# A change to a kernel

A Trainium2 kernel in raw Bass. Each change is traced through the code before it is run; then its result is given, and at the end why.

## The inputs

From the reference program:

~~~python
D_MODEL = 1024
BATCH = 1
SEQ = 256
DEPTH = 2
RET_HEAD_DIM = 128
RET_WIDTH = D_MODEL // 2
RET_HEADS = RET_WIDTH // RET_HEAD_DIM
HGRN_HEAD_DIM = 128
HGRN_WIDTH = D_MODEL - RET_WIDTH
HGRN_HEADS = HGRN_WIDTH // HGRN_HEAD_DIM
MIX_WIDTH = RET_WIDTH + HGRN_WIDTH
IN_WIDTHS = [RET_WIDTH] * 4 + [HGRN_WIDTH] * 5
IN_COLS = sum(IN_WIDTHS)
RET_CHUNK = 128
HGRN_CHUNK = 64
ROPE_BASE = 10000.0
N_EXPERTS = 16
CAPACITY_FACTOR = 2
EXPERT_FF = 1024
NORM_EPS = 1e-6
GRID_W = 64
CTX_LEN = 256
N_MIXERS = 2
N_POOL_GROUPS = 4
POOL_WINDOWS = (2, 4, 8, 16)
POOL_GROUP_DIM = D_MODEL // N_POOL_GROUPS
HEAD_DIM = 128
N_Q_HEADS = D_MODEL // HEAD_DIM
N_KV_HEADS = 2
Q_PER_KV = N_Q_HEADS // N_KV_HEADS
QKV_DIM = (N_Q_HEADS + 2 * N_KV_HEADS) * HEAD_DIM
ROPE_THETA = 10000.0
Q_BLOCK = 128
D_FF = 4 * D_MODEL
N_MOD = 6
EPS = 1e-6
N_POOL_LAYERS = (DEPTH + 1) // 2
N_ATTN_LAYERS = DEPTH // 2
_drawn_inputs = setup_inputs
def setup_inputs(seed=0):
    out = dict(first_inputs(seed))
    for name, value in second_inputs(seed + 1).items():
        if name != "x":
            out[name + "_2"] = value
    return out
def setup_inputs(seed=0):
    import zlib
    import numpy as np
    out = dict(_drawn_inputs(seed))
    spreads = {}
    factors = {'ret_norm_g': 3.622,
     'hgrn_norm_g': 3.33,
     'lower_bounds': 7.72,
     'norm2_g': 2.814,
     'final_norm_g': 2.946,
     'g_mix_pre_2': 3.313,
     'g_mlp_post_2': 2.847,
     'g_q_2': 8.0,
     'g_k_2': 8.0,
     'g_mix_post_2': 5.041,
     'pool_scale_2': 2.768}
    for name, (base, spread) in spreads.items():
        noise = np.random.default_rng([zlib.crc32(name.encode()), seed]).standard_normal(out[name].shape)
        drawn = base * np.exp(spread * noise) if base else spread * noise
        out[name] = __import__('jax').numpy.asarray(drawn.astype(out[name].dtype))
    for name, factor in factors.items():
        out[name] = (out[name] * factor).astype(out[name].dtype)
    return out
~~~

## The kernel

This version passes the check below. Parts that the changes do not touch are left out, as marked.

~~~python
import itertools
from contextlib import ExitStack
import numpy as np
import concourse.bass as bass
from concourse import mybir
ALU = mybir.AluOpType
ACT = mybir.ActivationFunctionType
F32 = mybir.dt.float32
F32R = mybir.dt.float32r
BF16 = mybir.dt.bfloat16
U8 = mybir.dt.uint8
U32 = mybir.dt.uint32
AX = mybir.AxisListType
P = 128
D = 1024
KC = D // P
S = 256
NT = S // P
# ... lines 19 to 22 left out
NEXP = 16
CAP = 2 * S // NEXP
# ... lines 25 to 29 left out
HEAD_SCALE = float(P) ** -0.5
WINDOWS = (2, 4, 8, 16)
GRID_W = 64
SLOT = 4096
RING1 = 6
RING2 = 4
LEVELS = (1, 2, 4, 8, 16, 32, 64)
# ... lines 37 to 46 left out
for _name, _w in (("ident", P), ("cos", NT * P), ("sin", NT * P), ("decay", H4 * 3 * P),
                  ("sel", 2), ("token", NT), ("delta", NEXP)):
    CONSTS[_name] = (_n, _n + _w)
    _n += _w
NCONST = _n
RQ, RK, RV, RG, HQ, HFF, HFB, HI, HG = range(9)
PROJECTIONS = (RQ, RK, HFF, HFB, HQ, RV, HI, RG, HG)
# ... lines 54 to 58 left out
NGROUP = NEXP // GROUP
# ... lines 60 to 67 left out
def build_program(nc, x, cols, w_in, w_out, w_router, w_gate, w_up, w_down, final_g, ctx_x, w_ada,
                  w_pool, pool_scale, w_qkv, g_qk, w_o, w_mlp_in, w_mlp_out, consts, masks,
# ... lines 70 to 73 left out
    def place(name, shape, dtype=F32, where=None):
        size = int(np.prod(shape[1:])) * (1 if dtype == U8 else 2 if dtype == BF16 else 4)
        offset = at[0] if where is None else here[where]
        here[name] = offset
        if where is None:
            at[0] += (size + 31) // 32 * 32
        return nc.alloc_sbuf_tensor_at(name, list(shape), dtype, offset=offset)
    ring = place("ring", [P, RING1, SLOT])
    ring_end = at[0]
    ident_all = place("consts_sb", [P, NCONST])
    col = place("cols_sb", [P, NCOLS])
    mods = place("mods", [P, DEPTH, NMOD * KC, 2])
    mod_gain = place("mod_gain", [P, DEPTH, 2, 2, KC])
    cT = place("silu_c", [P, KC, 32])
# ... lines 88 to 93 stand in the diff
    zeros = place("zeros", [P, P], BF16)
    mask = place("mask_sb", [P, len(LEVELS), P], U8)
    h = place("h", [P, NT, D])
    h_at = here["h"]
    first_at = at[0]
    xs = place("xs", [P, NT, D])
    xT = place("xT", [P, KC, S])
# ... lines 101 to 115 left out
    AD = place("hgrn_diag", [P, 2 * H4, P])
# ... lines 117 to 123 left out
    wr = place("router_sb", [P, KC, NEXP])
    logit = place("logit", [P, NT, NEXP])
    aff = place("affinity", [P, NT, NEXP])
    rstats = place("router_stat", [P, NT, 4])
    affT = place("affinityT", [NEXP, 2, S])
    top = place("top_gate", [NEXP, CAP])
    topi = place("top_index", [NEXP, CAP], U32)
    topf = place("top_index_f", [NEXP, CAP])
    spread = place("spread", [NEXP, 2, NEXP, CAP])
    onehot = place("onehot", [P, NT, NEXP * CAP])
# ... lines 134 to 158 left out
    cdiffT = place("ctx_diffT", [P, KC, S], where="xT")
    cxT = place("ctx_xT", [P, KC, S], where="xT")
# ... lines 161 to 208 left out
    xs_high = place("xs_high", [P, NT, KC, P], F32R, where="xs")
    xT_low = place("xT_low", [P, KC, S], F32R, where="xT")
    hidden_plan = {0: (0,), 1: (1,), 2: (2, 3)}
    output_plan = {0: (0, 1), 1: (2, 3)}
    def quarter(q):
        return slice(q * SLOT // 4, (q + 1) * SLOT // 4)
    psum = [es.enter_context(nc.psum_tensor(f"bank{i}", [P, 512], F32)) for i in range(8)]
    sems = {}
    def S_(name):
        if name not in sems:
            sems[name] = es.enter_context(nc.semaphore(name))
        return sems[name]
    landed = [S_(f"landed{i}") for i in range(RING1 + 2)]
    weights_used = S_("weights_used")
# ... lines 223 to 227 left out
    def K(name):
        a, b = CONSTS[name]
        return ident_all[:, a:b]
    ident = K("ident")
    items, free_at, count = {}, {}, [0, [0] * (RING1 + 2), [0] * (RING1 + 2)]
    def item(name, slot, dmas):
        count[1][slot] += 16 * dmas
        items[name] = (slot, count[0], count[1][slot])
        free_at[name] = count[2][slot]
# ... lines 237 to 250 stand in the diff
        for n in range(2):
            item(("w_out", layer, n), (c, a)[n], 1)
        count[2][4:6] = [count[0]] * 2
        for n, slot in zip(ADA_LATE[layer][0:2], (b, d)):
            item(("late", layer, n), slot, 1)
        slots = itertools.chain(MOE_SLOTS, itertools.cycle(MOE_SLOTS[2:]))
        for e in range(NEXP):
            for n in (0, 2):
                for part, slot in enumerate(sorted(itertools.islice(slots, 2))):
                    item(("moe", layer, e, n + part), slot, 1)
            for n in (4, 5):
                item(("moe", layer, e, n), next(slots), 1)
            if e in CTX_MID[layer]:
                item(("ctx", CTX_MID[layer][e]), next(slots), 1)
            for n in LATE_AFTER[layer].get(e, ()):
                item(("late", layer, n), next(slots), 1)
    order2 = sorted(range(RING2), key=lambda slot: count[2][slot])
    assert count[2][order2[1]] < count[0] - 1 and count[2][order2[2]] < count[0]
    n2 = 0
    for layer in range(DEPTH):
        for name in ([("mix2", layer, n) for n in range(1 if layer == 0 else 5)]
                     + [("mlp", layer, n) for n in range(16)]):
            item(name, order2[n2 % 4], 1)
            n2 += 1
    def wait_landed(pe, name):
        slot, _, value = items[name]
        pe.wait_ge(landed[slot], value)
        return slot_of(slot)
    def slot_of(slot):
        return ring[:, slot, :] if slot < RING1 else extra[:, slot - RING1, :]
    def pair_of(low, high):
        return ring[:, low:high + 1:high - low, :] if low < RING1 else extra[:, :, :]
# ... lines 283 to 295 left out
    def fill_and_release(ins, name, item_name):
        where_is[name] = (where_is[name][0], weights_used, items[item_name][1] + 1)
        ins.then_inc(weights_used, 1)
    def full(eng, name):
        bank, sem, value = where_is[name]
        eng.wait_ge(sem, value)
        return psum[bank]
    def freed(eng, name):
        eng.wait_ge(*read_by[name])
    def free(ins, name):
        ins.then_inc(bank_free[where_is[name][0]], 1)
    def split_item(l, j):
        whole = len(PROJECTIONS)
        return items[("mix", l, j) if j < whole else ("w_out", l, j - whole)]
    def split_half(l, j, half):
        slot, part = split_item(l, j)[0], slice(half * SLOT // 2, (half + 1) * SLOT // 2)
        return (ring[:, slot, part], w_high[:, (SPLITS * l + j) % 2, part],
                w_low[:, slot, part])
    class InTurn:
# ... lines 315 to 324 left out
        def then_inc(self, sem, n, value=None):
            self.ins.then_inc(sem, n)
            self.totals[id(sem)] = self.totals.get(id(sem), 0) + n
            self.mine = (sem, value or self.totals[id(sem)])
        def tick(self, _=None):
            self.then_inc(self.step, 1)
        def free(self, _, name):
            self.then_inc(read_by[name][0], 1, read_by[name][1])
    def low_half(subtract, eng, l, j, half):
# ... lines 334 to 345 stand in the diff
        ap = [[int(np.prod(x.shape[1:])), P], [step, 2], [2 * m, H4 * S // (2 * m)],
              [1, m] if wide else [0, m]]
        return bass.AP(x[:, :, :].tensor, first, ap)
    def in_place(x, m):
        return view(x, m, 0, m)
    def by_half(x, m):
        return view(x, m, 0, H4 * S + m)
    per_item = 16
    mlp_base = [items[("mlp", l, 0)][1] for l in range(DEPTH)]
# ... lines 355 to 357 left out
    def _(pe):
        mm, turn = nc.tensor.matmul, nc.tensor.transpose
        turned = [None]
        def transposes(tag, src, ready, first=4):
            for t in range(NT):
                ready(t)
                for b in range(4):
                    bank = (first + b) % 8
                    ps = take(pe, (tag, b), bank) if t == 0 else psum[bank]
                    for c in (2 * b, 2 * b + 1):
                        at_ = (c % 2) * S + t * P
                        ins = turn(ps[:, at_:at_ + P], src(t)[:, c * P:(c + 1) * P], ident)
# ... lines 370 to 387 left out
        def ada_item(layer, l_item, n, tag):
            w = wait_landed(pe, l_item).rearrange("p (c n) -> p c n", c=KC)
            if n == 0 and layer == 0:
# ... lines 391 to 398 left out
        def ada_columns(layer, n, tag, pieces):
            freed(pe, ("ada", layer, n))
# ... lines 401 to 408 left out
        pe.wait_ge(S_("consts"), 16)
        pe.wait_ge(S_("ones_ready"), 1)
        for l in range(DEPTH):
            transposes(("x1", l), lambda t: xs[:, t, :], xs_ready)
            proj_bank = [0]
            def take_proj(name, readers=1):
                b = proj_bank[0]
                proj_bank[0] = (b + 1) % 4
# ... lines 417 to 424 stand in the diff
                slot = split_item(l, j)[0]
                return [w.rearrange("p (c n) -> p c n", c=KC)
                        for w in (w_high[:, (SPLITS * l + j) % 2, :], w_low[:, slot, :])]
            def rows_times(ps, t, j, conversion):
                wh, wl = split_parts(j)
                for c in range(KC):
                    wait_split(j, c, conversion)
                    ins = product(ps[:, :], (xs_high[:, t, c, :], xT_low[:, c, t * P:(t + 1) * P]),
                                  (wh[:, c, :], wl[:, c, :]), c == 0, c == KC - 1)
                return ins
            def project_rows(n, kind, t):
                it = ("mix", l, n)
# ... lines 437 to 443 left out
            def project_features(n, kind):
                it = ("mix", l, n)
                wh, wl = split_parts(n)
                for pair in range(2):
                    name = ("proj", l, kind, pair)
                    ps = take_proj(name)
                    for head in (2 * pair, 2 * pair + 1):
                        part = slice(head * P, (head + 1) * P)
                        for c in range(KC):
                            wait_split(n, c)
                            ins = product(ps[:, (head % 2) * S:(head % 2 + 1) * S],
                                          (wh[:, c, part], wl[:, c, part]),
                                          (xs_high[:, :, c, :], xT_low[:, c, :]),
# ... lines 457 to 496 left out
            def hgrn_level(lv):
                pe.wait_ge(S_("level_ready"), len(WIDTHS) * l + lv + 1)
                kd, qd = kdec[:, lv % 2, :, :], (qeven, qodd)[lv % 2]
                for i in range(2):
                    name = ("level", l, lv, i)
                    ps = take(pe, name, 4 + i)
                    for j in range(H4):
                        if WIDTHS[lv] < P:
                            head, key, query = 2 * i + j // 2, j % 2, j % 2
                        else:
                            head, key, query = j, i, 1 - i
# ... lines 508 to 643 left out
            def gate_and_up(e):
# ... lines 645 to 650 left out
                for n in (0, 2):
# ... lines 652 to 662 left out
                    if n == 0:
                        ins.then_inc(weights_used, 2)
                ins.then_inc(weights_used, 2)
# ... lines 666 to 673 left out
            def down(e):
# ... lines 675 to 681 left out
                for n in range(2):
# ... lines 683 to 697 left out
                    else:
                        ins.then_inc(weights_used, 1)
# ... lines 700 to 873 left out
        def mlp(l):
# ... lines 875 to 882 left out
            with pe.Fori(0, 4) as i:
                for b in range(2):
                    pe.wait_ge(S_("w_split"), 16 * i + (64 * l + 4 * b + 4))
                    wh, wl = parts(b, KC)
                    for j in range(4):
# ... lines 888 to 896 left out
                        else:
                            ins.then_inc(weights_used, 1)
                for b in range(2):
# ... lines 900 to 902 left out
                    for t in range(tiles):
                        for half in range(2):
# ... lines 905 to 912 left out
                            if (t, half) == (tiles - 1, 1):
                                ins.then_inc(weights_used, 1)
# ... lines 915 to 991 left out
        ps = take(pe, "kT", 4)
# ... lines 993 to 1059 left out
    def _(act):
        turn = InTurn(act, "act_step")
        raw = nc.scalar.activation
        f, step, free = turn(raw), turn.tick, turn.free
        seen = {}
        def expect(name, k=1):
            seen[name] = seen.get(name, 0) + k
            act.wait_ge(S_(name), seen[name])
        def norm_stats(tiles, ready, src, junk, width=D, first=0):
            for t in range(tiles):
                ready(t)
                step(f(junk(t), src(t), ACT.Square, accum_out=ssq[:, first + t:first + t + 1]))
            cols_ = slice(first, first + tiles)
            f(std[:, cols_], ssq[:, cols_], ACT.Sqrt, bias=eps[:, :],
              scale=1.0 / width).then_inc(S_("std_ready"), 1)
        def odd_chunks(tag, out, gain, shift=None):
            for b in (1, 3):
                ps = full(act, (tag, b))
                for c in (2 * b, 2 * b + 1):
                    kw = {} if shift is None else {"bias": shift(c)}
                    at_ = (c % 2) * S
                    ins = f(out(c), ps[:, at_:at_ + S], ACT.Identity, scale=gain(c), **kw)
# ... lines 1082 to 1113 stand in the diff
            f(lb[:, 2, :, :], lb[:, 2, :, :], ACT.Exp).then_inc(S_("lower_exp"), 1)
            for i, name in enumerate(("c", "c_ctx")):
                f(cT[:, :, i], C(name), ACT.Silu).then_inc(S_("silu_c_ready"), 1)
        def x_tile_ready(l):
            def ready(t):
                if l == 0:
# ... lines 1120 to 1124 left out
        for l in range(DEPTH):
# ... lines 1126 to 1129 left out
            high_chunks(("x1", l), lambda c: C("norm1_g", KC * l + c))
# ... lines 1131 to 1135 left out
            for d, kind in enumerate((HFF, HFB)):
                if (l, d) == (1, 0):
                    act.wait_ge(S_("ctx_saved"), 32)
                for pair in range(2):
                    name = ("proj", l, kind, pair)
                    ps = full(act, name)
                    part = slice(2 * pair, 2 * pair + 2)
                    z = ps[:, :].rearrange("p (a t) -> p a t", a=2)
                    step(f(hf[:, 1 - d, part, :], z, ACT.Sigmoid))
                    free(f(hk[:, d, part, :], z, ACT.Sigmoid, scale=-1.0), name)
                high_item(l, 4 + d)
                if l == 0 and d == 0:
                    expect("lower_ready")
                for head in range(H4):
                    step(f(hf[:, 1 - d, head, :], hf[:, 1 - d, head, :], ACT.Identity,
                           scale=lb[:, 1, l, head:head + 1], bias=lb[:, 0, l, head:head + 1]))
                    ins = f(hk[:, d, head, :], hk[:, d, head, :], ACT.Identity,
                            scale=lb[:, 2, l, head:head + 1])
# ... lines 1154 to 1168 left out
            for t in range(2):
                name = ("same", l, t)
                ps = full(act, name)
                free(f(AD[:, 4 * t:4 * t + 4, :], ps[:, :].rearrange("p (a t) -> p a t", a=4),
# ... lines 1173 to 1180 left out
            for kind in PROJECTIONS:
# ... lines 1182 to 1199 left out
                if kind == HG:
# ... lines 1201 to 1209 left out
                    f(std[:, 0:NT], ssq[:, 0:NT], ACT.Sqrt, bias=eps[:, :],
                      scale=1.0 / W4).then_inc(S_("std_ready"), 1)
                    expect("ret_sum_ready")
                    f(rstat[:, 1, :, :], rstat[:, 0, :, :], ACT.Sqrt, bias=eps[:, :],
                      scale=1.0 / P).then_inc(S_("ret_std_ready"), 1)
# ... lines 1215 to 1228 left out
            for t in range(NT):
                ins = f(logit[:, t, :], ps[:, t * NEXP:(t + 1) * NEXP], ACT.Exp,
# ... lines 1231 to 1235 left out
            def ctx_stats(src):
                for t in range(NT):
                    step(f(cxn[:, t, :], src[:, t, :], ACT.Square,
                           accum_out=ssq[:, 2 + t:3 + t]))
                f(std[:, 2:4], ssq[:, 2:4], ACT.Sqrt, bias=eps[:, :],
                  scale=1.0 / D).then_inc(S_("std_ready"), 1)
# ... lines 1242 to 1250 left out
            def ctx_step(e):
# ... lines 1252 to 1263 left out
                elif (l, e) == (0, 5):
                    expect("ctx_x_ready", NT)
# ... lines 1266 to 1280 left out
                elif (l, e) == (1, 12):
                    expect("ctx_x_ready", NT)
# ... lines 1283 to 1285 left out
                elif (l, e) == (1, 14):
# ... lines 1287 to 1290 left out
                        step(f(cksq[:, t, :], ps[:, 0:NKV * P], ACT.Square))
                        free(f(cv[:, t, :], ps[:, NKV * P:2 * NKV * P], ACT.Copy), name)
                    expect("ctx_k_sum_ready")
                    f(ckst[:, 1, :], ckst[:, 0, :], ACT.Sqrt, bias=eps[:, :],
                      scale=1.0 / P).then_inc(S_("ctx_k_std_ready"), 1)
            for e in range(NEXP):
                g, i = divmod(e, GROUP)
# ... lines 1298 to 1303 stand in the diff
                        ps = full(act, name)
                        free(f(GT[:, 2 * part:2 * part + 2, :],
                               ps[:, :].rearrange("p (a t) -> p a t", a=2), ACT.Copy), name)
                    if part == 0:
                        name = ("ht", l, e)
                        ps = full(act, name)
                        free(f(hidT[:, :, :], ps[:, 0:S].rearrange("p (a b) -> p a b", a=2),
# ... lines 1311 to 1325 left out
        def next_rows(t):
            expect("x4_ready")
# ... lines 1328 to 1330 left out
        def post_norm(first, tiles=NT, ready=lambda t: expect("ys_ready")):
            norm_stats(tiles, ready, lambda t: ys[:, first + t, :],
                       lambda t: xs2[:, first + t, :], first=first)
        def bank_stats(t, names):
            for half, name in enumerate(names):
                ps = full(act, name)
                cell = (2 + t, t)[half]
                sem, value = read_by[name]
                f(xs2[:, t, half * 512:(half + 1) * 512], ps[:, :], ACT.Square,
                  accum_out=ssq[:, cell:cell + 1]).then_inc(sem, 1, value - 1)
                if half == 0:
                    step(f(std[:, cell:cell + 1], ssq[:, cell:cell + 1], ACT.Identity,
                           bias=eps[:, :], scale=1.0 / D))
            f(std[:, t:t + 1], ssq[:, t:t + 1], ACT.Sqrt, bias=std[:, 2 + t:3 + t],
              scale=1.0 / D).then_inc(S_("std_ready"), 1)
        def odd_modulated(t):
            name = ("xa", t, 1)
            ps = full(act, name)
            for c in range(4):
                ins = f(xT2[:, 4 + c, t * P:(t + 1) * P], ps[:, c * P:(c + 1) * P], ACT.Identity,
                        scale=mod_gain[:, 1, 0, 0, 4 + c:5 + c], bias=mods[:, 1, 4 + c, 0:1])
# ... lines 1352 to 1354 left out
        def mlp_high(l, i, n, quarters, used=None):
            slot, number, value = items[("mlp", l, n % 4)]
            shift = n // 4
            if 0 in quarters:
                act.wait_ge(landed[slot], per_item * (i + shift) + value)
                act.wait_ge(weights_used, used or 4 * (i + shift) + (number - 1))
            for q in quarters:
                raw(w_high[:, n % 2, quarter(q)], ring[:, slot, quarter(q)],
                    ACT.Copy).then_inc(S_("w_high_ready"), 1)
        def first_high(l):
            mlp_high(l, 0, 0, range(4), items[("mix2", l, 0)][1])
        def mlp(l):
            T, base_h, base_i = S, hid_done[l], mlp_base[l]
            def relus(i, b, units):
                for j in units:
                    if j < 3:
                        act.wait_ge(S_("hidden_full"), 6 * i + (24 * l + 3 * b + j + 1))
                    else:
                        act.wait_ge(weights_used, 4 * i + (base_i + b + 1))
# ... lines 1374 to 1388 left out
        def high_modulated(tag, l):
            for b in (1, 3):
                ps = full(act, (tag, b))
                for c in (2 * b, 2 * b + 1):
                    at_ = (c % 2) * S
                    step(f(x_full[:, c, :], ps[:, at_:at_ + S], ACT.Identity,
                           scale=mod_gain[:, l, 1, 0, c:c + 1],
# ... lines 1396 to 1415 left out
        for t in range(NT):
# ... lines 1417 to 1426 left out
            f(qst[:, 1, heads], qst[:, 0, heads], ACT.Sqrt, bias=eps[:, :],
              scale=1.0 / P).then_inc(S_("q_std_ready"), 1)
# ... lines 1429 to 1434 left out
            f(kst[:, 1, heads], kst[:, 0, heads], ACT.Sqrt, bias=eps[:, :],
              scale=1.0 / P).then_inc(S_("k_std_ready"), 1)
# ... lines 1437 to 1441 left out
        def exponentials(u):
            expect("score_max_ready")
            name = ("s", u)
            ps = full(act, name)
            free(f(pr[:, u % 2, :], ps[:, :], ACT.Exp, bias=soft[:, u % 4, 1:2],
                   scale=HEAD_SCALE, accum_out=soft[:, u % 4, 2:3]), name)
# ... lines 1448 to 1469 left out
    def _(dve):
        turn = InTurn(dve, "dve_step")
        tick, step, free = turn.tick, turn.tick, turn.free
        v = nc.vector
        tt, ts, stt = turn(v.tensor_tensor), turn(v.tensor_scalar), turn(v.scalar_tensor_tensor)
# ... lines 1475 to 1478 left out
        def expect(name, k=1):
            seen[name] = seen.get(name, 0) + k
            dve.wait_ge(S_(name), seen[name])
        def normalise(tiles, src, out, signal, first=0):
            expect("std_ready")
            step(reciprocal(rinv[:, first:first + tiles], std[:, first:first + tiles]))
            for t in range(tiles):
                ts(out(t), src(t), rinv[:, first + t:first + t + 1], None,
# ... lines 1487 to 1491 left out
        def even_chunks(tag, out, gain, shift=None):
            for b in (0, 2):
                ps = full(dve, (tag, b))
                for c in (2 * b, 2 * b + 1):
                    at_ = (c % 2) * S
                    if shift is None:
                        ins = ts(out(c), ps[:, at_:at_ + S], gain(c), None, ALU.mult)
                    else:
                        ins = ts(out(c), ps[:, at_:at_ + S], gain(c), shift(c), ALU.mult,
                                 ALU.add)
                    if c % 2 == 0:
                        tick(ins)
# ... lines 1504 to 1523 stand in the diff
            low = C("lower").rearrange("p (l h) -> p l h", l=DEPTH)
            step(tt(lb[:, 0, 0, :], low[:, 0, :], low[:, 1, :], ALU.max))
            tt(lb[:, 2, :, :], low, lb[:, 0, 0:1, :].broadcast_to([P, DEPTH, H4]),
               ALU.subtract).then_inc(S_("lower_shifted"), 1)
            expect("lower_exp")
            step(tt(lb[:, 0, 0, :], lb[:, 2, 0, :], lb[:, 2, 1, :], ALU.add))
# ... lines 1530 to 1533 left out
            tick(tt(lb[:, 0, 0, :], lb[:, 1, 0, :], lb[:, 1, 0, :], ALU.subtract))
            step(tt(lb[:, 0, 1, :], lb[:, 0, 1, :], lb[:, 1, 0, :], ALU.subtract))
            step(ts(lb[:, 1, :, :], lb[:, 0, :, :], -1.0, 1.0, ALU.mult, ALU.add))
            ts(lb[:, 2, :, :], lb[:, 1, :, :], HEAD_SCALE, None,
               ALU.mult).then_inc(S_("lower_ready"), 1)
            dve.wait_ge(S_("masks"), 16)
            copy(mask[:, :, :].rearrange("p a b -> p (a b)"),
                 AD[:, :, :].rearrange("p a b -> p (a b)")[:, 0:len(LEVELS) * P]).then_inc(
                S_("masks_ready"), 1)
        dve.wait_ge(S_("x_landed"), 16)
        for l in range(DEPTH):
# ... lines 1545 to 1550 left out
            if l == 0:
                dve.wait_ge(S_("cols"), 16)
            def second_half(b):
                if b == 1:
                    low_half(tt, dve, l, 0, 1)
            split_chunks(("x1", l), lambda c: C("norm1_g", KC * l + c), second_half)
# ... lines 1557 to 1563 stand in the diff
                for t in range(NT):
                    name = ("proj", l, kind, t)
                    ps = full(dve, name)
                    rows_ = ps[:, :].rearrange("p (h d) -> p h d", h=H4)
                    halves = ps[:, :].rearrange("p (h b d) -> p h b d", h=H4, b=2)
                    tick(tt(rope_t[:, 0, :].rearrange("p (h d) -> p h d", h=H4), rows_,
                            cos[:, t, :].unsqueeze(1).broadcast_to([P, H4, P]), ALU.mult))
                    for b in range(2):
                        ins = tt(rope_t[:, 1, :].rearrange("p (h b d) -> p h b d", h=H4, b=2)
                                 [:, :, b, :], halves[:, :, 1 - b, :],
                                 sin[:, t, b, :].unsqueeze(1).broadcast_to([P, H4, 64]), ALU.mult)
                        if b == 0:
                            tick(ins)
# ... lines 1577 to 1581 left out
            expect("forget_ready", 2)
# ... lines 1583 to 1586 left out
            for head in range(H4):
                name = ("ret_s", l, head)
                ps = full(dve, name)
                tick(tt(RS_[:, 0, head, :], ps[:, 0:S], decay[:, head, P:3 * P], ALU.mult))
                free(tt(RS_[:, 1, head, :], ps[:, S:2 * S], decay[:, head, 0:2 * P], ALU.mult),
                     name)
            def prepare(lv):
                m, qd = WIDTHS[lv], (qeven, qodd)[lv % 2]
                kd = view(kdec, m, (lv % 2) * H4 * S, m)
                if m == 1:
                    tick(copy(kd, by_half(hk, m)))
                else:
                    tick(tt(kd, by_half(hk, m), by_half(hx, m), ALU.mult))
                tt(in_place(qd, m), in_place(hq, m), by_half(hf, m),
                   ALU.mult).then_inc(S_("level_ready"), 1)
            def widen(lv):
# ... lines 1603 to 1608 left out
                if m == 1:
                    tick(memset(view(hx, m, m, H4 * S - m), 1.0))
                    tick(copy(split(after)[:, :, 0, :], late))
                    tick(copy(split(before)[:, :, 1, :], early))
                else:
                    tick(tt(split(after)[:, :, 0, :], split(after)[:, :, 0, :],
                            late.broadcast_to(shape), ALU.mult))
                    tick(tt(split(before)[:, :, 1, :], split(before)[:, :, 1, :],
                            early.broadcast_to(shape), ALU.mult))
                tick(tt(by_half(hf, m), by_half(hf, m), view(hf, m, m, H4 * S - 1, False),
                        ALU.mult))
            def merge(lv):
                for i in range(2):
                    name = ("level", l, lv, i)
                    ps = full(dve, name)
                    free(copy_where(AD[:, 4 * i:4 * i + 4, :],
# ... lines 1625 to 1843 left out
            for e in range(NEXP):
# ... lines 1845 to 1847 left out
                dve.wait_ge(S_("silu_g_ready"), l * NEXP + e + 1)
# ... lines 1849 to 1918 left out
        def mlp_low(l, i, n, quarters):
            slot = items[("mlp", l, n % 4)][0]
            for q in quarters:
                dve.wait_ge(S_("w_high_ready"), 16 * i + (64 * l + 4 * n + q + 1))
                nc.vector.tensor_tensor(w_low[:, slot, quarter(q)], ring[:, slot, quarter(q)],
                                        w_high[:, n % 2, quarter(q)].bitcast(F32),
                                        ALU.subtract).then_inc(S_("w_split"), 1)
        def first_low(l):
            mlp_low(l, 0, 0, range(4))
        def mlp(l, tag):
# ... lines 1929 to 1931 left out
            def squares(i, b, units):
                if 0 in units:
                    dve.wait_ge(weights_used, 4 * i + (base_i - 1 + b))
                for j in units:
# ... lines 1936 to 1942 left out
                    vector.tensor_tensor(h_low[:, b, j, 0:T], q,
                                         h_high[:, b, j, 0:T].bitcast(F32),
                                         ALU.subtract).then_inc(S_("hidden_ready"), 1)
            def sums(i, b, some, halves=(0, 1)):
                for t in some:
                    for half in halves:
                        k = (b * tiles + t) * 2 + half
                        if (t, half) == (tiles - 1, 1):
                            dve.wait_ge(weights_used, 4 * i + (base_i + 3 + b))
# ... lines 1952 to 2057 left out
        ps = full(dve, "kT")
# ... lines 2059 to 2092 left out
    def _(pool):
# ... lines 2094 to 2097 left out
        g.memset(eps[:, :], EPS).then_inc(S_("scattered"), 1)
        g.memset(cT[:, :, :], 0.0).then_inc(S_("ones_ready"), 1)
        for l in range(DEPTH):
# ... lines 2101 to 2103 left out
            pool.wait_ge(weights_used, items[("moe", l, 0, 1)][1] + 1)
# ... lines 2105 to 2144 left out
        tt = turn(g.tensor_tensor)
        def diagonal(l, which, s, post):
            at_ = (3 * which + 2) * KC
            tt(gate_col[:, :], mods[:, l, at_:at_ + KC, s], C(post, KC * l, KC), ALU.mult)
            turn.tick()
# ... lines 2150 to 2152 left out
        def split_odd_banks(tag):
            for b in (1, 3):
                freed(pool, (tag, b))
                part = slice(2 * b, 2 * b + 2)
                ins = tt(x_low[:, part, :], x_full[:, part, :], x_high[:, part, :].bitcast(F32),
                         ALU.subtract)
                if b == 1:
                    turn.tick()
# ... lines 2161 to 2165 left out
        slot, _, value = items[("mix2", 0, 0)]
        pool.wait_ge(landed[slot], value)
        w = ring[:, slot, 0:2048].rearrange("p (g k e) -> p g k e", g=4, k=2)
        scale = rows[:, 2, :].rearrange("p (g e) -> p g e", g=4)
        for k in range(2):
            ins = tt(w[:, :, k, :], w[:, :, k, :], scale, ALU.mult)
            if k == 0:
                turn.tick()
# ... lines 2174 to 2190 left out
    def _(sp):
        sp.dma_start(h[:, :, :], x.rearrange("(t p) d -> p t d", p=P)).then_inc(
            S_("x_landed"), 16)
        def load(name, sources, view):
            slot = items[name][0]
            if free_at[name]:
                sp.wait_ge(weights_used, free_at[name])
            for out_, src in zip(view(slot_of(slot)), sources):
                sp.dma_start(out_, src).then_inc(landed[slot], 16)
        def chunked(w):
# ... lines 2201 to 2206 stand in the diff
            def early(name):
                what, _, n = name
                if what == "mix":
                    kind = PROJECTIONS[n]
# ... lines 2211 to 2217 stand in the diff
                early(name)
            def late(n):
                load(("late", l, n), chunked(w_ada[l, :, n * 512:(n + 1) * 512]), eight)
            for n in ADA_LATE[l][0:2]:
                late(n)
            def load_ctx(what):
                if what == "pool":
                    load(("ctx", what), [w_pool.rearrange("g (k p) e -> p (g k) e", p=P)],
                         lambda s_: [s_[:, 0:2048].rearrange("p (c e) -> p c e", c=8)])
                elif what == "kv":
                    load(("ctx", what), chunked(w_qkv[:, 1024:1536]), eight)
                elif what % 2 == 0:
                    at_ = what // 2 * 512
                    load(("ctx", what), chunked(w_mlp_in[0, :, at_:at_ + 512]), eight)
                else:
                    at_ = what // 2 * 512
                    load(("ctx", what), chunked(w_mlp_out[0, at_:at_ + 512, :]), four)
            full(sp, ("hgrn_o", l, NT - 1))
            sp.wait_ge(S_("ret_sum_ready"), l + 1)
            for e in range(NEXP):
                for n in range(6):
                    if n < 4:
                        src = (w_gate, w_up)[n % 2][l, e, :, :].rearrange(
                            "(p a k) f -> a p (k f)", p=P, a=2)[n // 2]
                        load(("moe", l, e, n), [src], lambda s_: [s_])
                    else:
                        src = w_down[l, e, :, :].rearrange("(p a k) d -> a p (k d)", p=P,
                                                           a=2)[n - 4]
                        load(("moe", l, e, n), [src], lambda s_: [s_])
# ... lines 2247 to 2250 left out
        for l in range(DEPTH):
            if l == 0:
                load(("mix2", 0, 0), [w_pool.rearrange("g (k p) e -> p (g k) e", p=P)],
                     lambda s_: [s_[:, 0:2048].rearrange("p (c e) -> p c e", c=8)])
            else:
                for n in range(3):
                    load(("mix2", 1, n), chunked(w_qkv[:, n * 512:(n + 1) * 512]), eight)
                for n in range(2):
                    load(("mix2", 1, 3 + n), chunked(w_o[:, n * 512:(n + 1) * 512]), eight)
            with sp.Fori(0, 4) as i:
                for n in range(4):
                    slot, number, _ = items[("mlp", l, n)]
                    sp.wait_ge(weights_used, 4 * i + (number - RING2 + 1))
                    if n < 2:
                        src = w_mlp_in[l, :, bass.ds(i * 1024 + n * 512, 512)]
                        sp.dma_start(eight(ring[:, slot, :])[0],
                                     src.rearrange("(c p) n -> p c n", p=P)).then_inc(
                            landed[slot], 16)
                    else:
                        src = w_mlp_out[l, bass.ds(i * 1024 + (n - 2) * 512, 512), :]
                        sp.dma_start(four(ring[:, slot, :])[0],
                                     src.rearrange("(c p) n -> p c n", p=P)).then_inc(
                            landed[slot], 16)
        for t in range(NT):
            sp.wait_ge(S_("x4_ready"), X4_TOTAL - NT + t + 1)
            sp.dma_start(out[t * P:(t + 1) * P, :], x4[:, t, :]).then_inc(S_("stored"), 16)
        sp.wait_ge(S_("stored"), 16 * NT)
# ... lines 2278 to 2280 left out
def shape_constants():
    f = np.float32
    tok = np.arange(S)
    half = P // 2
# ... lines 2285 to 2300 left out
    consts = np.concatenate([np.eye(P), by_tile(cos), by_tile(sin), decay.reshape(P, -1), sel,
# ... lines 2302 to 2304 left out
    masks = np.stack([(s // (2 * m) == u // (2 * m)) & (s // m != u // m) for m in LEVELS],
                     1).astype(f)
    masks = masks.reshape(P, -1)
# ... lines 2308 to 2322 left out
def kernel(**inputs):
# ... lines 2324 to 2334 left out
    consts, masks, bands, rope2 = shape_constants()
# ... lines 2336 to 2353 left out
~~~

## The check

Each version is built for the chip and then run in the instruction-level simulator with its race detector on. The run must end, and the outputs must be finite and agree with the reference within bounds. A version can fail by a data race, a semaphore race, a deadlock, NaN or inf, wrong values, a read of memory that it has not written, or a refusal by the build. The simulator fills memory that was never written with NaN and refuses most reads of bytes that still belong to an earlier tile. The race detector takes semaphore waits and drains, with what follows from them, as order. Queue order serves between TensorE's matmuls and transposes, except in the row-tile case below; on another engine it does not order a compute instruction's write after an earlier compute instruction's read, whatever the distance. It also counts as data races, when nothing orders them, two engines on one PSUM bank and 32-partition quadrant, reads included; two matmuls from different row tiles of one tiling mode into one bank and quadrant; and two Pool instructions in which different Q7 cores both read or both write the same 16 partitions, the cores being counted from each operand's start partition. A wait on an engine's compute instruction covers its earlier compute instructions. Most reads of SBUF or PSUM bytes last written under another tensor's name are refused, padding included.

## Change 1, to the kernel above

~~~diff
--- before.py
+++ after.py
@@ -88,6 +88,7 @@
     ones = place("ones", [P, P])
     lb = place("lower_bound", [P, 3, DEPTH, H4])
     eps = place("eps", [P, 1])
+    spare = place("spare", [P, 1])
     ssq = place("ssq", [P, 4])
     std = place("std", [P, 4])
     rinv = place("rinv", [P, 4])
@@ -237,14 +238,13 @@
         count[0] += 1
         count[2][slot] = count[0]
     for layer in range(DEPTH):
-        a, c = sorted((0, 1), key=lambda slot: count[2][slot])
-        b, d = sorted((2, 3), key=lambda slot: count[2][slot])
+        a, b, c, d = sorted(range(4), key=lambda slot: count[2][slot])
         early = 0
         for n, kind in enumerate(PROJECTIONS):
             if (kind, 0) in EARLY_AFTER[layer]:
                 item(("ada", layer, early), d, 1)
                 early += 1
-            item(("mix", layer, n), (a, b, c, d, a, b, c, a, b)[n], 1)
+            item(("mix", layer, n), (a, b, c, d, a, b, c, a, b)[n], 2 if n == 0 else 1)
             if (kind, 1) in EARLY_AFTER[layer]:
                 item(("ada", layer, early), d, 1)
                 early += 1
@@ -334,12 +334,6 @@
         eng.wait_ge(S_("mix_high_ready"), 2 * (SPLITS * l + j) + half + 1)
         whole, high, low = split_half(l, j, half)
         subtract(low, whole, high.bitcast(F32), ALU.subtract).then_inc(S_("mix_low_ready"), 1)
-    def low_chunks(subtract, b):
-        part = slice(2 * b, 2 * b + 2)
-        high = xs_high[:, :, part, :].bitcast(F32).rearrange("p t c n -> p c t n")
-        return subtract(xT_low[:, part, :].rearrange("p c (t n) -> p c t n", t=NT),
-                        xT[:, part, :].rearrange("p c (t n) -> p c t n", t=NT), high,
-                        ALU.subtract)
     FORWARD, BACKWARD = 1, 0
     WIDTHS = LEVELS + (P,)
     def view(x, m, first, step, wide=True):
@@ -417,8 +411,7 @@
                 return take(pe, name, b, readers)
             def wait_split(j, c, conversion=None):
                 if conversion is not None and c % 2 == 0:
-                    b = c // 2
-                    pe.wait_ge(S_("mix_x_split"), 8 * l + 4 * conversion + b + 1)
+                    freed(pe, ((("x1", "mix")[conversion], l), c // 2))
                 if c % 4 == 0:
                     pe.wait_ge(S_("mix_low_ready"), 2 * (SPLITS * l + j) + c // 4 + 1)
             def split_parts(j):
@@ -1082,32 +1075,32 @@
                     if c % 2 == 0:
                         step(ins)
                 free(ins, (tag, b))
+        def root_table():
+            step(f(spare[:, :], eps[:, :], ACT.Sqrt))
         def high_chunks(tag, gain):
-            for b in (1, 3):
+            for b in range(4):
                 ps = full(act, (tag, b))
                 for c in (2 * b, 2 * b + 1):
                     at_ = (c % 2) * S
-                    step(f(xT[:, c, :], ps[:, at_:at_ + S], ACT.Identity, scale=gain(c)))
                     ins = f(xs_high[:, :, c, :],
                             ps[:, at_:at_ + S].rearrange("p (t n) -> p t n", t=NT),
                             ACT.Identity, scale=gain(c))
                     if c % 2 == 0:
                         step(ins)
-                free(ins, (tag, b))
+                ins.then_inc(S_("mix_x_high"), 1)
         def high_item(l, j):
             slot, _, value = split_item(l, j)
             before = split_item(l, j - 2)[1] + 1 if j >= 2 else items[("mix", l, 0)][1]
             if before:
                 act.wait_ge(weights_used, before)
-            act.wait_ge(landed[slot], value)
             for half in range(2):
+                act.wait_ge(landed[slot], value - 16 * (1 - half) if j == 0 else value)
                 whole, high, _ = split_half(l, j, half)
                 f(high, whole, ACT.Copy).then_inc(S_("mix_high_ready"), 1)
         act.dma_start(col[:, :], cols).then_inc(S_("cols"), 16)
-        act.dma_start(ident_all[:, :], consts).then_inc(S_("consts"), 16)
-        act.dma_start(AD[:, :, :].rearrange("p a b -> p (a b)")[:, 0:len(LEVELS) * P],
-                      masks).then_inc(S_("masks"), 16)
+        act.dma_start(ident_all[:, 0:P], consts[:, 0:P]).then_inc(S_("consts"), 16)
         act.wait_ge(S_("ones_ready"), 1)
+        root_table()
         act.wait_ge(S_("cols"), 16)
         def exp_and_silu():
             expect("lower_shifted")
@@ -1298,6 +1291,8 @@
                 ctx_step(e)
                 ps = full(act, ("gu", l, e))
                 f(silu_g[:, :], ps[:, 0:256], ACT.Silu).then_inc(S_("silu_g_ready"), 1)
+                if e == NEXP - 1:
+                    root_table()
                 for part in range(2):
                     if i == 1:
                         name = ("gt", l, g, part)
@@ -1504,20 +1499,16 @@
                 free(ins, (tag, b))
         def split_chunks(tag, gain, after=lambda b: None):
             for b in range(4):
-                if b % 2 == 0:
-                    ps = full(dve, (tag, b))
-                    for c in (2 * b, 2 * b + 1):
-                        at_ = (c % 2) * S
-                        tick(ts(xT[:, c, :], ps[:, at_:at_ + S], gain(c), None, ALU.mult))
-                        ins = ts(xs_high[:, :, c, :],
-                                 ps[:, at_:at_ + S].rearrange("p (t n) -> p t n", t=NT),
-                                 gain(c), None, ALU.mult)
-                        if c % 2 == 0:
-                            tick(ins)
-                    free(ins, (tag, b))
-                else:
-                    freed(dve, (tag, b))
-                low_chunks(tt, b).then_inc(S_("mix_x_split"), 1)
+                expect("mix_x_high")
+                ps = full(dve, (tag, b))
+                for c in (2 * b, 2 * b + 1):
+                    at_ = (c % 2) * S
+                    ins = stt(xT_low[:, c, :].rearrange("p (t n) -> p t n", t=NT),
+                              ps[:, at_:at_ + S].rearrange("p (t n) -> p t n", t=NT), gain(c),
+                              xs_high[:, :, c, :].bitcast(F32), ALU.mult, ALU.subtract)
+                    if c % 2 == 0:
+                        tick(ins)
+                free(ins, (tag, b))
                 after(b)
         def lower_bounds():
             dve.wait_ge(S_("cols"), 16)
@@ -1557,7 +1548,7 @@
             low_item(1)
             if l == 0:
                 lower_bounds()
-            dve.wait_ge(S_("consts"), 16)
+            dve.wait_ge(S_("tables"), 16)
             cos = K("cos").rearrange("p (t d) -> p t d", t=NT)
             sin = K("sin").rearrange("p (t b d) -> p t b d", t=NT, b=2)
             for i, kind in enumerate((RQ, RK)):
@@ -2201,6 +2192,9 @@
             return [w.rearrange("(c p) n -> p c n", p=P)]
         def eight(slot_):
             return [slot_.rearrange("p (c n) -> p c n", c=KC)]
+        def halves(slot_):
+            w = eight(slot_)[0]
+            return [w[:, 4 * half:4 * half + 4, :] for half in range(2)]
         def four(slot_):
             return [slot_.rearrange("p (c n) -> p c n", c=4)]
         for l in range(DEPTH):
@@ -2211,7 +2205,15 @@
                     src = w_in[l, :, kind * 512:(kind + 1) * 512]
                 else:
                     src = (w_ada if what == "ada" else w_out)[l, :, n * 512:(n + 1) * 512]
-                load(name, chunked(src), eight)
+                if name == ("mix", l, 0):
+                    load(name, [src[half * 512:(half + 1) * 512, :].rearrange(
+                        "(c p) n -> p c n", p=P) for half in range(2)], halves)
+                else:
+                    load(name, chunked(src), eight)
+                if name == ("mix", 0, 0):
+                    sp.dma_start(ident_all[:, P:], consts[:, P:]).then_inc(S_("tables"), 16)
+                    sp.dma_start(AD[:, :, :].rearrange("p a b -> p (a b)")[:, 0:len(LEVELS) * P],
+                                 masks).then_inc(S_("masks"), 16)
             names = ([("mix", l, n) for n in range(len(PROJECTIONS))]
                      + [("w_out", l, n) for n in range(2)] + [("ada", l, n) for n in ADA_EARLY[l]])
             for name in sorted(names, key=lambda name: (free_at[name], items[name][1])):
~~~

### Trace

1. The hunks in order.
 - A new `spare` [P,1], 4 bytes, padded to 32.
 - `a, b, c, d` are sorted over slots 0 to 3, and `("mix", l, 0)` counts two DMAs.
 - `low_chunks` goes.
 - `wait_split` waits with `freed` on the transposed banks in place of `mix_x_split`.
 - `root_table` is new. `high_chunks` covers four banks, writes no `xT`, and increments `mix_x_high`.
 - `high_item` waits on `landed[slot]` per half.
 - Of `consts`, ScalarE's queue loads only `consts[:, 0:P]`.
 - `root_table` also runs at `e == NEXP - 1`.
 - `split_chunks` makes the low part with one `stt` from PSUM.
 - VectorE waits on `tables`.
 - `halves` splits item mix 0 into two DMAs; `tables` and `masks` move to the SP queue.

2. Does `root_table` read `eps` and write `spare` safely? GpSimd writes `eps`, then memsets `cT` with `ones_ready`. ScalarE waits `ones_ready` ≥ 1, and a wait covers that engine's earlier instructions. `spare` is only ever written, by turned instructions through `step`. `spare` is never read. Closed.

3. Slots. In layer 0 all counts are 0, so the stable sort gives a,b,c,d = 0,1,2,3, where it was 0,2,1,3. The nine mix items take 0,1,2,3,0,1,2,0,1; `w_out` takes 2,0; late takes 1,3. Each load waits `free_at[name]`, recomputed by `item`. `w_low[:, slot]` follows the same slot, and the mlp uses slots up to 3 of it, so the index stays in range. Whether `w_low[:, 2]` shares bytes with something live at `w_out` rests on left-out placements, and no guess is made.

4. The split of x. Does ScalarE write `xs_high` over `xs` while TensorE still reads it? Chunk c of `xs_high[:, t, c, :]` is exactly columns c*128 to c*128+127 of `xs` tile t. Bank b is announced after both tiles' transposes of chunks 2b and 2b+1, and `full(act, (tag, b))` waits for that. First trip b=0: chunks 0,1. Last b=3: chunks 6,7. Closed by that wait.

5. Do ScalarE and VectorE collide on one bank? ScalarE finishes both chunks of bank b, the first stepped, then `ins.then_inc(S_("mix_x_high"), 1)`. VectorE does `expect("mix_x_high")`, reaching 1,2,3,4 for x1 in layer 0, before it reads the bank. Two engines never read bank b together. Only VectorE frees, and its free follows ScalarE's reads. TensorE's `freed` for pair c//2 therefore covers high and low parts alike.

6. Is the `stt` legal? It has one PSUM tensor, one SBUF tensor and a [P,1] scalar, with SBUF output `xT_low`. The Trainium skill's PSUM page allows VectorE at most one PSUM tensor input, and that holds. It computes ps*gain − high, the old value. The bytes at `xT` are now written only as `xT_low` before TensorE reads `xT_low`.

7. Constants. TensorE's `ident` is columns 0:128, covered by `consts` 16. The cos, sin and decay readers on VectorE follow `tables` 16. `AD` receives the masks from SP; VectorE waits `masks` 16, copies, and increments `masks_ready`. Other readers of `sel`, `token` or `delta` are left out. `tables` and `masks` are each fed by one DMA, so a wait of 16 there means everything landed.

8. Item mix 0, layer 0. `item` adds `16 * 2`, so slot 0 has value 32. `load` loops over two sources:
 `sp.dma_start(out_, src).then_inc(landed[slot], 16)`
 twice, on one semaphore, with no wait between. DMA A fills chunks 0 to 3, elements 0 to 2047 of the slot; DMA B fills chunks 4 to 7, elements 2048 to 4095. `split_half` half 0 is 0:2048, half 1 is 2048:4096, so sizes match.

9. Now the wait:
 `act.wait_ge(landed[slot], value - 16 * (1 - half) if j == 0 else value)`
 Half 0 waits 32 − 16 = 16; half 1 waits 32. Can 16 be reached without all of A? Both DMAs are in flight and both raise `landed[0]`. The Trainium skill's page DMA: Bandwidth & Descriptors says a DMA's 16 is made of separate engine completions, and that with two DMAs in flight on one semaphore a wait for the first one's count can pass on the second one's early increments. It also says that one issuing queue does not give completion order. So 8 of A plus 8 of B, or all 16 of B, satisfy the wait.

10. Does anything else order A before the half-0 copy? `before` for j=0 is `items[("mix", l, 0)][1]`, which is 0 in layer 0, so no wait there. Other ScalarE waits (`cols`, `ones_ready`, the x1 banks) come from other producers. TensorE's own wait on item mix 0, if any, comes after the conversion and does not protect ScalarE's read. Nothing closes it. Layer 1 repeats it: value V, half 0 waits V − 16, with both loads issued after one `weights_used` wait.

11. Do other intermediate waits of this sort exist? Mlp loads have one DMA per item, and the next load into the slot waits `weights_used`, behind the previous landing. `stored` is waited only at the full 32. `landed[slot]` at half 0 of mix 0 is the only wait that two unordered increments can meet.

12. Weighing. The bank split and table preload close on the printed lines; step 7 leaves other readers of the constants open. The slot reorder has an unseen aliasing part. The half-0 wait is a structural fault on every schedule: the wait at 16 can be met by either DMA's increments. The same fault seen as memory is ScalarE reading bytes that A may still write. Since the ambiguity sits in the wait itself, the forecast is a semaphore race, with a data race as the nearest alternative. A pass remains possible only if same-queue DMAs count as completing in order.

Verdict before the run: it fails with a semaphore race (chance of passing: 22 in 100).

### Result

The version failed with a semaphore race.

~~~text
SemaphoreRace: Activation (I-7262) waits for semaphore $100 landed0 >= 16, which can be met by SP (I-11683) (incremented it to 16) and also by SP (I-11684) (incremented it to 32): on hardware the wait may pass after either.
~~~

## Trying a fix

Step 9 found this: on `landed0`, `Activation (I-7262)` waits for 16, which `SP (I-11683)` or `SP (I-11684)` can supply. Each half needs its own completion semaphore. Half 1 gets one; half 0 keeps `landed`, with one DMA counted. Layer 1 shares these lines.

~~~diff
--- before.py
+++ after.py
@@ -245,5 +245,5 @@
                 item(("ada", layer, early), d, 1)
                 early += 1
-            item(("mix", layer, n), (a, b, c, d, a, b, c, a, b)[n], 2 if n == 0 else 1)
+            item(("mix", layer, n), (a, b, c, d, a, b, c, a, b)[n], 1)
             if (kind, 1) in EARLY_AFTER[layer]:
                 item(("ada", layer, early), d, 1)
@@ -1095,5 +1095,8 @@
                 act.wait_ge(weights_used, before)
             for half in range(2):
-                act.wait_ge(landed[slot], value - 16 * (1 - half) if j == 0 else value)
+                if (j, half) == (0, 1):
+                    act.wait_ge(S_("mix0_rest_landed"), 16 * (l + 1))
+                else:
+                    act.wait_ge(landed[slot], value)
                 whole, high, _ = split_half(l, j, half)
                 f(high, whole, ACT.Copy).then_inc(S_("mix_high_ready"), 1)
@@ -2207,6 +2210,8 @@
                     src = (w_ada if what == "ada" else w_out)[l, :, n * 512:(n + 1) * 512]
                 if name == ("mix", l, 0):
-                    load(name, [src[half * 512:(half + 1) * 512, :].rearrange(
-                        "(c p) n -> p c n", p=P) for half in range(2)], halves)
+                    load(name, chunked(src[0:512, :]), halves)
+                    sp.dma_start(halves(slot_of(items[name][0]))[1],
+                                 chunked(src[512:1024, :])[0]).then_inc(
+                        S_("mix0_rest_landed"), 16)
                 else:
                     load(name, chunked(src), eight)
~~~

Each wait now meets one DMA's full 16. The second DMA still follows the slot's `weights_used` wait, and layer 1's increments follow layer 0's waits through that `weights_used` wait. `zip` takes only the first view in `load`, and later `landed` totals drop by 16 with the increments. One semaphore more is used. The main risk is a hidden fault in the slot reorder or in an unprinted reader of the tables; a pass is still likelier. Chance of passing: 77 in 100.

The patched version passed the check.

The run confirms that separate counts for the two halves remove the semaphore race; it was not run on a chip. The patch cures the fault, and half 0 can still start early. The forecast's `weights_used` wait exists only where `if free_at[name]` holds: in layer 0 the value is 0. The slot order passed, but no run tested it alone.

## Why change 1 failed

The deciding rule is in the Trainium skill's DMA: Bandwidth & Descriptors: engines complete independently, so two DMAs in flight on one semaphore can fill a count meant for the first, and the issuing queue gives no completion order.

The original kernel issued one DMA per item and waited for its full `value` before either half.

A chip would be harmed too: ScalarE could copy half 0 before it has landed. Not run on a chip.

The trace in hindsight. The forecast was right, and steps 8 and 9 decided it. The message confirms their arithmetic for layer 0. It does not show the same wait in layer 1, which step 10 reads from the code. Step 3 left the aliasing of `w_low[:, 2]` open because placements are left out, and step 7 left other readers of the constants open. The patched version keeps the new slot order and the `tables` load, so the simulator raised nothing there; for the chip this settles nothing.

To carry over. When several DMAs raise one semaphore, for instance because one load is split so that a consumer can start early, check every wait below the full total: if the DMAs are in flight together, the lower count does not say which has landed, or that any of them has.
